# A change to a kernel

A Trainium2 kernel in raw Bass. Each change is traced through the code before it is run; then its result is given, and at the end why.

## The inputs

From the reference program:

~~~python
D_MODEL = 1024
BATCH = 1
SEQ = 512
DEPTH = 1
D_PLE = 256
HEAD_DIM = 64
ROPE_DIM = HEAD_DIM // 4
ROPE_THETA = 500000.0
N_HEADS_A = 8
N_HEADS_B = 8
WIDTH_A = N_HEADS_A * HEAD_DIM
WIDTH_B = N_HEADS_B * HEAD_DIM
N_IDX_HEADS = 8
IDX_DIM = 64
TOPK_MAX = 256
Q_BLOCK = 128
EPS = 1e-6
NEG = -1e30
SPLITS = (WIDTH_A, HEAD_DIM, HEAD_DIM, WIDTH_A,
          N_IDX_HEADS * IDX_DIM, IDX_DIM, N_IDX_HEADS,
          WIDTH_B, WIDTH_B, WIDTH_B, N_HEADS_B, WIDTH_B)
D_IN = sum(SPLITS)
DEPTH_2 = 2
GRID_W = 64
CTX_LEN = 256
D_MIX = D_MODEL
BRANCH_W = D_MIX // 2
A_HEADS = 8
A_QK = BRANCH_W // (2 * A_HEADS)
A_V = 2 * A_QK
CONV_W = 3
C_HEADS = 8
C_HEAD_DIM = BRANCH_W // C_HEADS
NA_KH = 8
NA_KW = 16
D_GROUPS = 8
D_GROUP_W = BRANCH_W // D_GROUPS
ROPE_BASE = 10000.0
N_EVEN = (DEPTH_2 + 1) // 2
N_ODD = DEPTH_2 // 2
EVEN_IN = 8 * BRANCH_W
ODD_IN = 6 * BRANCH_W
_drawn_inputs = setup_inputs
def setup_inputs(seed=0):
    out = dict(first_inputs(seed))
    for name, value in second_inputs(seed + 1).items():
        if name != "x":
            out[name + "_2"] = value
    return out
def setup_inputs(seed=0):
    import zlib
    import numpy as np
    out = dict(_drawn_inputs(seed))
    spreads = {}
    factors = {'g_post': 13.034,
     'g_ple': 17.108,
     'lam_a_2': 64.0,
     'subln_a_2': 34.301,
     'rpb_c_2': 38.17,
     'b_mod_2': 7.485,
     'norm_pre_2': 2.787,
     'norm_post_2': 3.896}
    for name, (base, spread) in spreads.items():
        noise = np.random.default_rng([zlib.crc32(name.encode()), seed]).standard_normal(out[name].shape)
        drawn = base * np.exp(spread * noise) if base else spread * noise
        out[name] = __import__('jax').numpy.asarray(drawn.astype(out[name].dtype))
    for name, factor in factors.items():
        out[name] = (out[name] * factor).astype(out[name].dtype)
    return out
~~~

## The kernel

This version passes the check below. Parts that the changes do not touch are left out, as marked.

~~~python
from contextlib import ExitStack
import numpy as np
import concourse.bass as bass
from concourse import mybir
F32 = mybir.dt.float32
F32R = mybir.dt.float32r
ALU = mybir.AluOpType
ACT = mybir.ActivationFunctionType
AX = mybir.AxisListType
P = 128
S = 512
L = 256
D = 1024
NK = D // P
ST = S // P
LT = L // P
# ... lines 17 to 24 left out
ROOM = 4
# ... lines 26 to 41 left out
WINDOW = 256
# ... lines 43 to 45 left out
UNITS = {}
_n = 0
for _name, _k in STREAM:
    UNITS[_name] = list(range(_n, _n + _k))
    _n += _k
N_UNITS = _n
GRANULES = []
# ... lines 53 to 178 left out
        self.tiles, self.keys, self.maps, self.wide = tiles, keys, maps, wide
# ... lines 180 to 188 left out
def build(nc, dram, out):
    with ExitStack() as ctx:
# ... lines 191 to 195 left out
        XH, XL = (sb(n, [P, NK, S], F32R) for n in ("x_high", "x_low"))
        CH, CL = (sb(n, [P, NK, L], F32R) for n in ("ctx_high", "ctx_low"))
# ... lines 198 to 200 left out
        BH, BL = (sb(n, [P, 4, S], F32R) for n in ("b_high", "b_low"))
# ... lines 202 to 208 left out
        TAB = sb("tables_sb", [P, 2, S])
# ... lines 210 to 216 left out
        MA = sb("merge_a", [P, NK, S])
# ... lines 218 to 224 left out
        CHA, CLA = (t[:, :, :].rearrange("p (a two) n -> p a (two n)", two=2) for t in (CH, CL))
# ... lines 226 to 234 left out
        PS = ctx.enter_context(nc.psum_tensor("psum", [P, 8 * 512], F32))
# ... lines 236 to 244 left out
        def sig(name):
            if name not in named:
                named[name] = sem(name)
            return named[name]
        def tile_in(t):
            return sig(f"x_in{t}" if t < ST else f"ctx_in{t - ST}")
        before, begun, tile_norm = {}, {}, {}
# ... lines 252 to 285 left out
        fed, ended = {"i": [], "ab": [], "n": [], "e": []}, {}
# ... lines 287 to 291 left out
        def consumed(eng, key):
            b, n = fills[key]
            eng.wait_ge(bank_free[b], n + 1)
# ... lines 295 to 308 left out
        ATT = {
# ... lines 310 to 318 left out
        def prep_of(name, pr):
            return PREPS[name] + pr
        def query_place(p):
            return QM[:, p % 4, 0, :], QM[:, p % 4, 1, :]
# ... lines 323 to 327 left out
        INDEX = [(pr, t, hh) for pr in range(HEADS // 2) for t in range(1, ST) for hh in range(2)]
# ... lines 329 to 331 left out
        EVEN = [(x, pr, t, hh) for pr in range(HEADS // 2) for x, n in ((False, LT), (True, ST))
# ... lines 333 to 346 left out
        A_QI = arena(7712, 4, S)
        A_SCW = arena(7712, 3, S)
        A_SC = arena(9760, 3, S)
# ... lines 350 to 357 left out
        ROPE_A = ([("keys", A_KF[:, 0, :], K_SWAPPED)]
                  + [(c, q[:, j, :], A_SWAPPED[:, j, :]) for c, q in (("qi", A_QI), ("qa", A_QA)) for j in range(4)])
# ... lines 360 to 372 left out
        G_CX = arena(9216, LT, D)
        G_X3N = [MA[:, 0:2, :].rearrange("p a n -> p (a n)"), arena(5120, D), TAB.rearrange("p a n -> p (a n)"),
                 MA[:, 2:4, :].rearrange("p a n -> p (a n)")]
        rows_of = lambda tiles: [tiles[:, t, :] for t in range(tiles.shape[1])]
        G_T = arena(8192, 4, S)
        E_Q = arena(0, 4, S + L)
        E_V = arena(3072, LT + ST, 512)
# ... lines 380 to 409 left out
        E_O = arena(6144, ST + LT, D)
# ... lines 411 to 413 left out
        N_V = arena(2048, ST + LT, 512)
        N_B = arena(5120, 9, WINDOW)
# ... lines 416 to 431 left out
        PAIR_BIAS = lambda h: N_B[:, 4 * (h % 2):4 * (h % 2) + 4, :].rearrange("p t n -> p (t n)")
# ... lines 433 to 435 left out
        def _(pe):
# ... lines 437 to 444 left out
            def open_two(key, b):
                open_bank(key, b)
                if count[b + 1]:
                    pe.wait_ge(bank_free[b + 1], count[b + 1])
                tied[b + 1] = (bank_free[b], count[b])
# ... lines 450 to 456 stand in the diff
                return open_bank(key, pool[0][n % len(pool[0])])
            def fills_bank(mm, key):
                mm.then_inc(bank_full[fills[key][0]], 1)
            used, tied, unit_read = [0], {}, set()
            by_k = lambda hi, lo, n: [(hi[:, k, :], lo[:, k, :]) for k in range(n)]
            X, C, B, CA = (by_k(*p) for p in ((XH, XL, NK), (CH, CL, NK), (BH, BL, 4), (CHA, CLA, 4)))
            split = lambda name: lambda k: pe.wait_ge(sig(name), k + 1)
            turned = lambda name: lambda k: consumed(pe, (name, k))
            due = []
            def tiles(chunk, k, x, c=None, part="xc"):
                units, spec = UNITS[chunk], SPEC[chunk]
                u = units[k]
                pe.wait_ge(w_hi, u + 1)
                pe.wait_ge(w_lo, u + 1)
                wh, wl = PLACE[u]
                mine = [i for i, s in enumerate(spec) if s[0][-1] in part or ("x" in part and s[0][-1] != "c")]
                gives_back = part == "xc" or u in unit_read
                unit_read.add(u)
                for i in mine:
                    kind, j, a, b = spec[i]
                    n_tiles = 2 if chunk in NARROW else len(spec)
                    key, kk = (chunk, i % n_tiles), k * len(spec) // n_tiles + i // n_tiles
                    first, last = kk == 0, kk == len(units) * len(spec) // n_tiles - 1
                    acc = next_bank(key) if first else BANK[fills[key][0]]
                    hi, lo = (c if kind.endswith("c") else x)[kk]
                    if kind == "fc":
                        one, two = slice(a, a + P), slice(a + P, b)
                        for n, (w, r) in enumerate(((wh, hi), (wh, lo), (wl, hi))):
                            pe.matmul(acc[:, 0:L], w[:, one], r, start=(first and n == 0), stop=False)
                        passes = ((wh[:, two], hi), (wh[:, two], lo), (wl[:, two], hi))
                        o = acc[:, L:2 * L]
                    elif kind == "f":
                        passes = ((wh[:, a:b], hi), (wh[:, a:b], lo), (wl[:, a:b], hi))
                        o = acc[0:b - a, :]
                    else:
                        rows = slice(P * j, P * j + P)
                        passes = ((hi[:, rows], wh[:, a:b]), (hi[:, rows], wl[:, a:b]),
                                  (lo[:, rows], wh[:, a:b]))
                        o = acc[:, 0:b - a]
                    for n, (l, r) in enumerate(passes):
                        mm = pe.matmul(o, l, r, start=(first and n == 0 and kind != "fc"),
                                       stop=(last and n == len(passes) - 1))
                    if last:
                        fills_bank(mm, key)
                        bk, n = fills[key]
                        if i == mine[-1] and gives_back:
                            unit_done[u] = (bank_full[bk], n + 1)
                    elif i == mine[-1] and gives_back:
                        used[0] += 1
                        mm.then_inc(w_used, 1)
                        unit_done[u] = (w_used, used[0])
                    yield
            def slim(chunk):
                units = UNITS[chunk]
                for part, x in enumerate((X, C)):
                    key = (chunk, part)
                    acc = open_bank(key, 6 + part)
                    for k in range(NK):
# ... lines 515 to 521 left out
                        for n, (l, r) in enumerate(((wh, hi), (wh, lo), (wl, hi))):
                            mm = pe.matmul(o, l, r, start=k == 0 and n == 0, stop=k == NK - 1 and n == 2)
                        if k == NK - 1:
# ... lines 525 to 533 left out
            def unit(chunk, k, x, c=None, part="xc"):
                for _ in tiles(chunk, k, x, c, part):
                    pass
            def stream(*chunks):
                for chunk in chunks:
                    for k in range(len(UNITS[chunk])):
                        yield from tiles(chunk, k, X)
            def feed(phase, pieces, n):
                before = set(unit_done)
                for _ in range(n):
                    next(pieces, None)
                new = set(unit_done) - before
                fed[phase].append(max(new) if new else (fed[phase] or [-1])[-1])
                for chunk, units in UNITS.items():
                    if units[-1] in new:
                        ended[chunk] = (phase, len(fed[phase]) - 1)
                while closed:
                    closed_at[closed.pop(0)] = (phase, len(fed[phase]) - 1)
# ... lines 552 to 572 left out
            def gemm(chunk, x, c=None, ready=None, midway=None, part="xc"):
                n = len(UNITS[chunk])
                for k in range(n):
                    if ready:
                        ready(k)
                    unit(chunk, k, x, c, part)
                    if chunk in GUEST and k in GUEST_AT.get(chunk, (1, 5)):
                        modulate(*GUEST[chunk], int(k > 1))
                    if k == min(3, n - 2):
                        turn_due()
                    if k == 5 and midway:
                        midway()
                if chunk in GUEST and GUEST[chunk][1] < 4:
                    due.append(GUEST[chunk])
# ... lines 587 to 621 left out
            def turn_pairs(name, src, pairs=range(NK // 2)):
                for p in pairs:
                    acc = next_bank((name, p))
                    for k in range(2):
                        for t in range(LT):
# ... lines 627 to 629 left out
            def score_pair(keys, banks, prep, t, kh, kl, more=()):
                pe.wait_ge(sig("qm"), prep + 1)
                qh, ql = (q[:, P * t:P * t + P] for q in query_place(prep))
                accs = [open_bank(key, bank)[:, 0:kh.shape[-1]] for key, bank in zip(keys, banks)]
# ... lines 634 to 643 left out
            accs = [next_bank(("xT", k)) for k in range(NK)]
            for t in range(ST):
                pe.wait_ge(sig("xn"), t + 1)
                for k in range(NK):
# ... lines 648 to 650 left out
            gemm("keys", X, ready=turned("xT"))
            gemm("qi", X)
            unit("qa", 0, X)
            unit("qa", 1, X)
# ... lines 655 to 662 left out
            for k in range(2, NK):
                unit("qa", k, X)
            pe.wait_ge(sig("ki_split"), 2)
            pool[0] = UPPER
            pieces, n_pieces = stream("qb", "kb"), 2 * 4 * NK
            for first in range(0, len(INDEX), 4):
                for i in (first, first + 2):
                    pr, t, _ = INDEX[i]
                    w = P * (t + 1)
                    b = (i + 2) % 4
                    score_pair([("i", i), ("i", i + 1)], (b, b + 1), prep_of("i", pr), t,
# ... lines 674 to 678 left out
            gemm("ga", X)
            pool[0] = (5, 6, 7, 4, 2, 3)
            gemm("gb", X)
            pool[0] = (0, 1, 2, 3, 5, 6)
            gemm("vb", X)
            def score_both(s):
# ... lines 685 to 697 left out
                accs = score_pair(keys, (s % 3, (s + 1) % 3), prep_of(name, pr), t, kh, kl, more=name == "b")
# ... lines 699 to 705 left out
            def turn_both(s):
# ... lines 707 to 710 left out
                for kt in range(ATT[name].tile(i) + 1):
                    mm = pe.transpose(acc[:, P * kt:P * kt + P], A_P[:, i % 4, P * kt:P * kt + P], ident)
                fills_bank(mm, key)
            def values_both(n):
                name, d = BOTH_DUOS[n]
# ... lines 716 to 721 stand in the diff
                    for hh in range(2):
                        head = 2 * pr + hh
                        v = A_VW[:, kt, 0:64] if name == "a" else A_VB[:, kt, 64 * head:64 * head + 64]
# ... lines 725 to 732 stand in the diff
                if s >= 8 and s % 2 == 0:
                    values_both((s - 8) // 2)
                if s < len(BOTH) and s % 2 == 0:
# ... lines 736 to 741 left out
            gemm("mb0", X)
            gemm("mb1", X)
            gemm("ba0", B, ready=split("oa_lo"))
            gemm("ba1", B)
            gemm("bb0", CA, ready=split("ob_lo"))
# ... lines 747 to 751 left out
            gemm("bb1", CA, ready=turn_input)
            gemm("wo0", X, ready=split("mrg_lo"))
# ... lines 754 to 760 left out
            by_tiles("wo1", X, guest_between("wo1"))
            gemm("ple0", B, ready=turned("pT"))
            gemm("ple1", B)
            def behind(name, src, turning, summing, done):
                def ready(k):
                    if k in (1, 2):
                        pool[0] = turning
                        turns(name, ST, src, range(2 * k + 2, 2 * k + 4))
                        pool[0] = summing
                    done(k)
                return ready
# ... lines 772 to 775 left out
            gemm("pg0", X, ready=behind("x1T", rows_of(M_X), (4, 5), pool[0], turned("x1T")))
            pe.wait_ge(sig("cn"), LT)
# ... lines 778 to 786 left out
            by_tiles("pg1", X, last_pair)
            def gate_rows(layer, parts=(4, 5)):
                for i in parts:
                    consumed(pe, (f"mod{layer}_{i}", 0))
# ... lines 791 to 795 left out
            pe.wait_ge(sig("cT_lo"), NK // 2)
            pool[0] = (5, 7)
            for k in range(NK):
                unit("e_q", k, X, C, "c")
# ... lines 800 to 802 left out
            for k in range(4):
                unit("e_k", k, X, C, "c")
# ... lines 805 to 808 left out
            for k in range(4, NK):
                unit("e_k", k, X, C, "c")
            pool[0] = (5, 7, 1, 2)
            gemm("e_q", X, C, ready=behind("x2T", G_XN, (3, 0), pool[0], split("x2T_lo")), part="x")
            pool[0] = (3, 0, 4, 6)
            gemm("e_k", X, C, part="x")
            for k in range(NK):
                pool[0] = (5, 7, 1, 2, 4, 6)
                unit("e_v", k, X, C)
# ... lines 818 to 831 left out
            def turn_even(s, c):
# ... lines 833 to 835 left out
                for kt in range(c, min(keys_of(s) // P, c + 4)):
                    mm = pe.transpose(acc[:, P * (kt - c):P * (kt - c) + P], map_place(s, 0)[:, P * kt:P * kt + P], ident)
                fills_bank(mm, key)
            def values_even(d):
# ... lines 840 to 843 left out
                if d == 0:
                    for i in range(ST + LT):
# ... lines 846 to 848 left out
                for kt in range(n):
                    for hh in range(2):
                        head = 2 * pr + hh
                        mm = pe.matmul(acc[64 * hh:64 * hh + 64, 0:P], E_V[:, kt, 64 * head:64 * head + 64],
                                       E_PT[:, 2 * (d % 2) + hh, P * kt:P * kt + P], start=kt == 0, stop=kt == n - 1)
# ... lines 854 to 867 left out
            unit("gc", 0, X, C)
            turn_even(n - 3, 4)
            unit("gc", 1, X, C)
            turn_even(n - 2, 0)
            values_even(n // 2 - 2)
            unit("gc", 2, X, C)
            turn_even(n - 2, 4)
            unit("gc", 3, X, C)
            turn_even(n - 1, 0)
            unit("gc", 4, X, C)
            turn_even(n - 1, 4)
            for k in range(5, NK):
                unit("gc", k, X, C)
                if k == 5:
                    values_even(n // 2 - 1)
                if k >= 5:
                    for i in range(2 * (k - 5), 2 * (k - 5) + 2):
                        pe.wait_ge(sig("sq"), i + 1)
# ... lines 886 to 895 stand in the diff
                    gate_rows(0, (5,))
# ... lines 897 to 935 stand in the diff
                keys = [("n", "S", 2 * d + hh) for hh in range(2)]
                accs = [open_bank(key, 2 * (d % 2) + hh) for hh, key in enumerate(keys)]
                qh, ql = (q[:, P * t:P * t + P] for q in query_place(prep_of("n", pr)))
# ... lines 939 to 948 left out
                qm_last[prep_of("n", pr)] = keys[-1]
# ... lines 950 to 957 left out
                    mm = pe.transpose(acc[:, P * n:P * n + P], p[:, P * n:P * n + P], ident)
                fills_bank(mm, key)
            def values_near(d):
# ... lines 961 to 966 stand in the diff
                acc = open_bank(key, 5)
                for n, v in enumerate(near_values(t)):
                    for hh in range(2):
# ... lines 970 to 986 left out
            gemm("ud", X)
            gate_rows(1)
            gemm("dft", B, ready=turned("ud"))
# ... lines 990 to 995 left out
            mixed = [(KH[:, k, 0:S], KL[:, k, 0:S]) for k in range(4)] + X[4:]
            gemm("oo0", mixed, ready=split("nix_lo"))
            for t in range(ST):
                rows = slice(P * t, P * t + P)
                acc = next_bank(("oo1", t))
                for k, u in enumerate(UNITS["oo1"]):
# ... lines 1002 to 1005 left out
                    for n, (l, w) in enumerate(((hi, wh), (hi, wl), (lo, wh))):
                        mm = pe.matmul(acc[:, :], l[:, rows], w, start=k == 0 and n == 0, stop=k == NK - 1 and n == 2)
# ... lines 1008 to 1011 left out
        def _(pool):
            def low_weights(first, last):
                for u in range(first, last + 1):
# ... lines 1015 to 1018 left out
                    pool.tensor_tensor(PLACE[u][1], RAW[:, g % 2, u % 4, :],
                                       PLACE[u][0].bitcast(F32), ALU.subtract).then_inc(w_lo, 1)
            def low_query(name, pr):
                p = prep_of(name, pr)
                high, out = query_place(p)
                pool.wait_ge(sig("qm_hi"), p + 1)
                pool.wait_ge(sig("qm"), p)
                pool.tensor_tensor(out, QUERIES[name][:, pr, :], high.bitcast(F32), ALU.subtract).then_inc(sig("qm"), 1)
            at = UNITS["gb"][-1] + ROOM
            low_weights(0, at - 1)
            low_query("a", 0)
            low_weights(at, UNITS["vb"][-1] + ROOM - 1)
            at = UNITS["vb"][-1] + ROOM
            for s in range(len(BOTH)):
# ... lines 1033 to 1035 left out
                if s:
                    low_weights(at, fed["ab"][s - 1] + ROOM)
                    at = max(at, fed["ab"][s - 1] + ROOM + 1)
            low_weights(at, UNITS["ub_0"][-1])
            at = UNITS["ub_0"][-1] + 1
            for s in range(len(EVEN)):
# ... lines 1042 to 1045 left out
                low_weights(at, fed["e"][2 * s + 1] + ROOM)
                at = max(at, fed["e"][2 * s + 1] + ROOM + 1)
            last = UNITS["n_v"][-1] + ROOM - 1
            low_weights(at, UNITS["n_v"][1])
            low_query("n", 0)
            low_weights(UNITS["n_v"][2], last)
            at = last + 1
            for s in range(ATT["n"].steps):
                if s % 8 == 2 and s // 8 < 3:
                    low_query("n", s // 8 + 1)
                if s:
                    low_weights(at, fed["n"][s - 1] + ROOM)
                    at = max(at, fed["n"][s - 1] + ROOM + 1)
# ... lines 1059 to 1061 left out
        def _(sp):
# ... lines 1063 to 1117 left out
            for g in range(N_GRANULES):
# ... lines 1119 to 1146 left out
                elif g >= 2:
                    _, mod, half = GRANULES[g - 2]
# ... lines 1149 to 1161 left out
        def _(act):
            at = [0]
            def high(upto):
                while at[0] <= min(upto, N_UNITS - 1):
                    u = at[0]
                    g = granule_of(u)
                    if u % 4 == 0:
                        act.wait_ge(raw_in[g % 2], 16 * (g // 2 + 1))
                    if before_in_place[u] is not None:
                        act.wait_ge(*unit_done[before_in_place[u]])
                    act.copy(PLACE[u][0], RAW[:, g % 2, u % 4, :]).then_inc(w_hi, 1)
                    at[0] += 1
            def ahead(chunk):
                high(UNITS[chunk][-1] + ROOM - 1)
            def link(ins):
                n = act_step[0] = act_step[0] + 1
                ins.then_inc(sig("act_step"), 1)
                act.wait_ge(sig("act_step"), n)
            act_step = [0]
            def rms(name, n, src, ready, junk, c=SSQ, each=False):
                squares_summed, b = stage("squares_summed", name, n)
                for t in range(n):
                    ready(t)
# ... lines 1185 to 1204 left out
            def guest_rows(host):
                layer, i = GUEST[host]
                key = (f"mod{layer}_{i}", 0)
# ... lines 1208 to 1217 left out
            def prep(name, pr, q):
                p = prep_of(name, pr)
                if place_before(name, p) is not None:
                    filled(act, qm_last[place_before(name, p)])
                act.copy(query_place(p)[0], q).then_inc(sig("qm_hi"), 1)
# ... lines 1223 to 1231 left out
            for k in range(NK):
                if k < ROOM:
# ... lines 1234 to 1249 left out
            link(act.activation(W1, Z, ACT.Abs))
# ... lines 1251 to 1256 left out
            for hh in range(2):
                act.copy(CT[64 * hh:64 * hh + HEADS, :], A_F[0:HEADS, 1, :]).then_inc(sig("ct_hi"), 1)
            def prep_i(pr):
# ... lines 1260 to 1268 stand in the diff
                if c == "qi":
                    high(UNITS["qa"][5])
                    act.wait_ge(sig("rope_a_out"), 1)
# ... lines 1272 to 1277 left out
            def prep_b(pr):
                consumed(act, ("qb", pr))
                prep("b", pr, A_QB[:, pr, :])
            for n, i in enumerate(INDEX_SUMS):
                pr, t, hh = INDEX[i]
# ... lines 1283 to 1290 stand in the diff
                frees(act.activation(A_R[:, n % 2, 0:w], ps[:, 0:w], ACT.Relu), ("i", i))
                if ended["qb"] == ("i", n - 1):
                    for j in range(4):
                        ps = filled(act, ("qb", j))
                        frees(act.activation(A_QB[:, j, :], ps[:, :], ACT.Copy, scale=0.125), ("qb", j))
# ... lines 1296 to 1306 left out
            ahead("vb")
            for t in range(ST):
                ps = filled(act, ("vb", t))
                frees(act.copy(A_VB[:, t, :], ps[:, :]), ("vb", t))
            guest_rows("vb")
# ... lines 1312 to 1352 left out
            for s in range(len(BOTH) + 8):
# ... lines 1354 to 1362 left out
                if 1 <= s <= len(BOTH):
                    high(fed["ab"][s - 1] + ROOM)
# ... lines 1365 to 1369 left out
            next_unit = UNITS["mb0"][0] + ROOM
# ... lines 1371 to 1378 left out
            for j in range(NK):
# ... lines 1380 to 1439 left out
            rms("cx", LT, lambda t: G_CX[:, t, :], lambda t: act.wait_ge(sig(f"ctx_in{t}"), 16), M_JUNK, c=8)
# ... lines 1441 to 1528 left out
            def values_even(d):
                x, pr, t, _ = EVEN[2 * d]
# ... lines 1531 to 1542 left out
            for s in range(n):
# ... lines 1544 to 1551 left out
                if s:
                    fed_even(s - 1)
                    high(fed["e"][2 * s - 1] + ROOM)
            gate_units = UNITS["gc"]
            turned_even(n - 3, 0)
            high(fed["e"][2 * n - 1] + ROOM)
            turned_even(n - 3, 4)
            high(gate_units[0] + ROOM)
            turned_even(n - 2, 0)
            values_even(n // 2 - 2)
            high(gate_units[1] + ROOM)
            turned_even(n - 2, 4)
            high(gate_units[2] + ROOM)
            turned_even(n - 1, 0)
            high(gate_units[3] + ROOM)
# ... lines 1567 to 1571 left out
            high(gate_units[3] + ROOM)
            for n, i in enumerate(SIX):
                ps = filled(act, ("ms", i))
                frees(act.activation(E_RS[:, i, :], ps[:, :], ACT.Ln, bias=col("eps"), scale=1.0 / 64), ("ms", i))
                if n % 2:
                    high(gate_units[4 + n // 2] + ROOM)
# ... lines 1578 to 1583 left out
            def high_mixed(gated, his, tiles):
                for n, i in enumerate(SIX):
                    act.wait_ge(sig(gated), n + 1)
                    act.copy(his[i], tiles[i]).then_inc(sig("mix_hi"), 1)
                    if gated == "gc_g" and n % 3 == 2:
                        high(UNITS["e_ga"][1 + n // 3] + ROOM)
# ... lines 1590 to 1594 left out
            high(UNITS["e_ga"][0] + ROOM)
            high_mixed("gc_g", [BH[:, j, :] for j in range(4)] + [KH[:, 2 * p:2 * p + 2, 0:L] for p in range(2)], six_of(E_Y))
            ahead("e_ga")
            high(UNITS["eo0"][3])
            gates("e_ga", "e_ga_g", "gc_g")
            high_mixed("e_ga_g", [XH[:, j, :] for j in range(4)] + [CH[:, 2 * p:2 * p + 2, :] for p in range(2)], six_of(E_Q))
            high(UNITS["eo0"][0] + ROOM)
# ... lines 1602 to 1606 left out
            def mixed_out(c, tiles):
                for t in tiles:
# ... lines 1609 to 1616 left out
            def x3_ready(t):
# ... lines 1618 to 1620 left out
                if n < ST + LT:
# ... lines 1622 to 1632 left out
            high(UNITS["n_q"][3])
            mixed_out(0, range(ST, ST + LT))
            high(UNITS["n_q"][-1])
            act.wait_ge(sig("x3_out"), 16 * ST)
            affine_split("x3T", lambda: mixed_out(1, range(ST, ST + LT)))
            def context_out(t):
                e_ready(ST + t)
# ... lines 1640 to 1646 stand in the diff
            ahead("n_q")
            for i in range(4):
                ps = filled(act, ("n_q", i))
                frees(act.activation(N_QT[:, i, :], ps[:, :], ACT.Copy, scale=0.125), ("n_q", i))
            ahead("n_k")
            for i in range(6):
                ps = filled(act, ("n_k", i))
# ... lines 1654 to 1656 left out
            guest_rows("n_k")
            def prep_n(pr):
                consumed(act, ("n_q", pr))
                prep("n", pr, N_QT[:, pr, :])
            prep_n(0)
            ahead("n_v")
            for t in range(ST):
                ps = filled(act, ("n_v", t))
                frees(act.copy(N_V[:, t, :], ps[:, :]), ("n_v", t))
# ... lines 1666 to 1674 left out
            def between(n):
                t, lower = divmod(n, 2)
                of, to = (slice(0, 64), slice(64, P)) if lower else (slice(64, P), slice(0, 64))
                consumed(act, ("n_v", t + lower))
# ... lines 1679 to 1699 left out
            for s in range(steps + 6):
# ... lines 1701 to 1703 left out
                if s:
                    high(fed["n"][s - 1] + ROOM)
# ... lines 1706 to 1735 left out
            for j in range(4):
                ps = filled(act, ("fmix", j))
                act.copy(N_ODD[:, j, 0:HALF - 1], ps[:, HALF + 1:S]).then_inc(sig("odd_out"), 1)
            high(UNITS["oo0"][3])
# ... lines 1740 to 1745 stand in the diff
            act.dma_start(N_QT[:, 0:2, :].rearrange("p a n -> p (a n)"), columns_of(dram["x3"], 3)).then_inc(sig("x_in3"), 16)
            high(UNITS["oo1"][-1])
            for t in range(ST):
                ps = filled(act, ("oo0", t))
                act.activation(M_JUNK[:, 0:512], ps[:, :], ACT.Square, accum_out=scr(SSQ + t)).then_inc(sig("out_squared"), 1)
                act.wait_ge(sig("out_squared"), t + 1)
            link(act.activation(scr(SSQ, ST), scr(SSQ, ST), ACT.Identity, bias=col("eps"), scale=1.0 / D))
            act.activation(scr(95), scr(95), ACT.Sqrt)
            for t in range(ST):
                ps = filled(act, ("oo1", t))
                act.activation(M_JUNK[:, 0:512], ps[:, :], ACT.Square, accum_out=scr(8 + t)).then_inc(sig("out_squared"), 1)
                act.wait_ge(sig("out_squared"), ST + t + 1)
# ... lines 1758 to 1762 left out
        def _(dve):
            dve_step = [0]
            def link(ins):
                dve_step[0] += 1
                ins.then_inc(sig("dve_step"), 1)
                dve.wait_ge(sig("dve_step"), dve_step[0])
            def root_of(name, n, t, c=SSQ):
                root_made, b = stage("root_made", name, n)
                dve.wait_ge(root_made, b + t + 1)
                link(dve.reciprocal(scr(c + t), scr(c + t)))
            def rms(name, n, c=SSQ):
                root_made, b = stage("root_made", name, 1)
                dve.wait_ge(root_made, b + 1)
                link(dve.reciprocal(scr(c, n), scr(c, n)))
# ... lines 1777 to 1781 left out
            def tile_root(name, t, c):
                dve.wait_ge(sig("tile_root"), tile_norm[name, t])
                link(dve.reciprocal(scr(c + t), scr(c + t)))
# ... lines 1785 to 1797 left out
            def low(out, x, hi, hi_name, n):
                dve.wait_ge(sig(hi_name), n)
                return dve.tensor_tensor(out, x, hi.bitcast(F32), ALU.subtract)
# ... lines 1801 to 1809 left out
            for k in range(NK):
                ps = filled(dve, ("xT", k))
                dve.wait_ge(sig("xT_hi"), k + 1)
                frees(dve.scalar_tensor_tensor(XL[:, k, :], ps[:, :], col("g_pre", k), XH[:, k, :].bitcast(F32),
                                               ALU.mult, ALU.subtract), ("xT", k))
            link(dve.memset(MX[:, :, :], 0.0))
# ... lines 1816 to 1821 left out
            link(dve.tensor_tensor(lam4[:, :, 0, :], lam4[:, :, 0, :], lam4[:, :, 1, :], ALU.mult))
            dve.tensor_reduce(scr(80, 2), lam4[:, :, 0, :], AX.X, ALU.add).then_inc(sig("lam_dot"), 1)
# ... lines 1824 to 1827 left out
            link(dve.memset(W2, 1.0))
            dve.wait_ge(sig("lam_exp"), 1)
            link(dve.tensor_tensor(scr(82), scr(81), scr(80), ALU.subtract))
            link(dve.tensor_scalar(scr(82), scr(82), -LAM_INIT, None, ALU.add))
            link(dve.tensor_scalar(scr(83), col("subln"), 1.0 - LAM_INIT, None, ALU.mult))
# ... lines 1833 to 1836 left out
            link(dve.scalar_tensor_tensor(Z, Z, 0.0, W1, ALU.min, ALU.subtract))
            dve.tensor_tensor_scan(W1, W2, Z, 0.0, ALU.mult, ALU.subtract).then_inc(sig("f_sum"), 1)
            dve.wait_ge(sig("ct_clear"), 1)
            dve.wait_ge(sig("ct_hi"), 1)
            for hh in range(2):
                dve.tensor_tensor(CT[64 * hh + 32:64 * hh + 32 + HEADS, :], W1, CT[0:HEADS, :].bitcast(F32), ALU.subtract)\
# ... lines 1843 to 1856 left out
            def rope_a(i):
# ... lines 1858 to 1860 left out
                yield
                dve.tensor_tensor(swapped, swapped, TAB[:, 1, :], ALU.mult).then_inc(sig("rope_a_part"), 1)
                yield
# ... lines 1864 to 1872 stand in the diff
                    frees(dve.tensor_scalar(A_WI, ps[:, :, 8:16], IDX_SCALE, None, ALU.mult), ("vw", 0))
                    consumed(dve, ("vw", 0))
                if i == 1:
                    for n, (k, own) in enumerate(KEY_HALVES):
# ... lines 1877 to 1889 stand in the diff
                if n % 6 == 0 and pr + 1 < HEADS // 2:
                    prep_i(pr + 1)
                consumed(dve, ("i", i))
# ... lines 1893 to 1895 left out
                else:
                    dve.wait_ge(sig("idx_sum"), summed[t] + 1)
                    ins = dve.scalar_tensor_tensor(acc, r, A_WI[:, t, h:h + 1], acc, ALU.mult, ALU.add)
# ... lines 1899 to 1917 left out
            def modulation(layer, parts, rows=None):
# ... lines 1919 to 1935 left out
                if 3 in parts:
# ... lines 1937 to 1939 left out
                    link(dve.scalar_tensor_tensor(MC[:, layer, 8:16, :], MC[:, layer, 8:16, :], 1.0,
                                                  COLS[:, a:b].unsqueeze(2).broadcast_to((P, 8, 2)), ALU.add, ALU.mult))
            link(dve.tensor_scalar(A_MASK[:, 0:P], square("causal"), -1.0, None, ALU.mult))
            tiles = [(t, P * (t + 1), A_SC[:, t - 1, 0:P * (t + 1)], A_SCW[:, t - 1, 0:P * (t + 1)],
                      scr(TOP8 + 8 * (t - 1), 8)) for t in range(1, ST)]
            for t, w, sc, work, best in tiles:
                turn_of(t, dve.tensor_tensor(sc[:, P * t:w], sc[:, P * t:w], square("causal"), ALU.add))
            for n in range(TOPK // 8):
                for t, w, sc, work, best in tiles:
                    tile_ready(t)
                    turn_of(t, dve.max(best, work if n else sc))
                for t, w, sc, work, best in tiles:
# ... lines 1952 to 1957 left out
            for t, w, sc, work, best in tiles:
                tile_ready(t)
                link(dve.tensor_scalar(A_MASK[:, mask_at(t):mask_at(t) + w], work, TAKEN / 2, -NEG, ALU.is_gt, ALU.mult))
# ... lines 1961 to 1980 left out
            def max_b(i, t, m):
                ps = filled(dve, ("b", "S", i, 0))
                dve.tensor_reduce(scr(NEGMAX + i % 4), ps[:, 0:P * (t + 1)], AX.X, ALU.max, negate=True)\
# ... lines 1984 to 2154 left out
            def fed_even(s):
                for key, (_, f) in closed_at.items():
# ... lines 2157 to 2183 left out
            for i in SIX:
                pairs, own = ((i,), range(LT, LT + ST)) if i < 4 else ((2 * i - 8, 2 * i - 7), range(LT))
                for pr in pairs:
                    for t in own:
                        consumed(dve, ("e", "O", (LT + ST) * pr + t))
                dve.tensor_tensor(squares_of[i], values[i], values[i], ALU.mult).then_inc(sig("sq"), 1)
            def gates(chunk, name, tiles):
                for n, i in enumerate(SIX):
                    dve.wait_ge(sig(f"{name}_sig"), n + 1)
                    ps = filled(dve, (chunk, i))
                    frees(dve.tensor_tensor(tiles[i], tiles[i], ps[:, :] if i < 4 else pair(ps), ALU.mult), (chunk, i))
                for n, i in enumerate(SIX):
                    consumed(dve, (chunk, i))
                    gt = E_G[:, n, :]
                    dve.tensor_tensor(tiles[i], tiles[i], gt if i < 4 else pair(gt), ALU.mult).then_inc(sig(name), 1)
            def low_mixed(lows, his, tiles, before):
                for n, i in enumerate(SIX):
                    low(lows[i], tiles[i], his[i], "mix_hi", before + n + 1).then_inc(sig("mix_lo"), 1)
# ... lines 2202 to 2213 left out
            gates("e_ga", "e_ga_g", values)
# ... lines 2215 to 2217 left out
            def x3_normed(t):
                tile_root("x3", t, 0)
                dve.tensor_scalar(G_X3N[t], E_O[:, t, :], scr(t), None, ALU.mult).then_inc(sig("x3n"), 1)
# ... lines 2221 to 2228 left out
            def add_all(name, first, n):
                x3_normed = normed_out(name, n, lambda t: E_O[:, first + t, :], "c3n" if first else "x3n",
                                       lambda t: E_O[:, first + t, :] if first else G_X3N[t], c=first)
# ... lines 2232 to 2239 left out
            affine_split("x3T", 1)
            weigh("eo_c", LT, lambda t: E_O[:, ST + t, :], lambda t: E_ROW[:, 1, :])
            rms("eo_c", LT, c=ST)
            add_all("x3_c", ST, LT)
            affine_pairs("c3T", 1)
            for i in range(6):
                ps = filled(dve, ("n_k", i))
# ... lines 2247 to 2253 stand in the diff
            def max_n(i, t):
                hh, pr = i % 2, i // (2 * ST)
                key, p = ("n", "S", i), N_P[i % 4]
# ... lines 2257 to 2261 left out
                bias = N_B[:, block:9:8 - block, :]
# ... lines 2263 to 2266 left out
            def norm_n(i, t):
                dve.wait_ge(sig("n_exp"), i + 1)
                link(dve.reciprocal(scr(RINV + i % 4), scr(ROWSUM + i % 4)))
# ... lines 2270 to 2290 left out
            for j in range(4):
                dve.wait_ge(sig("gn_sig"), j + 1)
                link(dve.tensor_tensor(N_G[:, j, :], N_G[:, j, :], MA[:, j, :], ALU.mult))
# ... lines 2294 to 2304 left out
            for j in range(4):
# ... lines 2306 to 2310 left out
                frees(dve.tensor_tensor(whole[:, HALF + 1:S], even[:, HALF - 1:0:-1], odd[:, HALF - 2::-1], ALU.subtract),
# ... lines 2312 to 2321 left out
            for t in range(ST):
                ps = filled(dve, ("oo0", t))
                dve.wait_ge(sig("out_squared"), t + 1)
                link(dve.tensor_tensor(N_O[:, t, 0:512], ps[:, :], N_ROW[:, 0:512], ALU.mult))
# ... lines 2326 to 2332 stand in the diff
                link(dve.reciprocal(scr(8 + t), scr(8 + t)))
                for part in (slice(0, 512), slice(512, D)):
                    dve.scalar_tensor_tensor(N_O[:, t, part], N_O[:, t, part], scr(8 + t), x[:, part], ALU.mult, ALU.add)\
# ... lines 2336 to 2349 left out
~~~

## The check

Each version is built for the chip and then run in the instruction-level simulator with its race detector on. The run must end, and the outputs must be finite and agree with the reference within bounds. A version can fail by a data race, a semaphore race, a deadlock, NaN or inf, wrong values, a read of memory that it has not written, or a refusal by the build. The simulator fills memory that was never written with NaN and refuses most reads of bytes that still belong to an earlier tile. The race detector takes semaphore waits and drains, with what follows from them, as order. Queue order serves between TensorE's matmuls and transposes, except in the row-tile case below; on another engine it does not order a compute instruction's write after an earlier compute instruction's read, whatever the distance. It also counts as data races, when nothing orders them, two engines on one PSUM bank and 32-partition quadrant, reads included; two matmuls from different row tiles of one tiling mode into one bank and quadrant; and two Pool instructions in which different Q7 cores both read or both write the same 16 partitions, the cores being counted from each operand's start partition. A wait on an engine's compute instruction covers its earlier compute instructions. Most reads of SBUF or PSUM bytes last written under another tensor's name are refused, padding included.

## Change 1, to the kernel above

~~~diff
--- before.py
+++ after.py
@@ -450,7 +450,7 @@
                 return PS[:, 512 * b:512 * b + 1024]
             ALL, LOWER, UPPER, LAST = tuple(range(8)), tuple(range(4)), tuple(range(4, 8)), (6, 7)
             APART_E = (0, 1, 2, 3, 6, 7)
-            GATED, MEANS = (0, 1, 6, 2, 3, 7), (4, 5)
+            MEANS, GATED = (3, 7), (4, 5, 0, 1, 6, 2)
             pool = [ALL]
             def next_bank(key):
                 n = turn[pool[0]] = turn.get(pool[0], -1) + 1
@@ -716,6 +716,9 @@
                 pr, t = ATT[name].duos[d]
                 for hh in range(2):
                     consumed(pe, (name, "T", 2 * d + hh, 0))
+                if (name, d) == ("b", 0):
+                    for kt in range(ST):
+                        consumed(pe, ("vb", kt))
                 key = (name, "O", d)
                 acc = open_bank(key, 5)
                 for kt in range(t + 1):
@@ -725,8 +728,6 @@
                         mm = pe.matmul(acc[64 * hh:64 * hh + 64, 0:P], v,
                                        A_PT[:, 2 * (d % 2) + hh, P * kt:P * kt + P], start=kt == 0, stop=kt == t)
                 fills_bank(mm, key)
-            for t in range(ST):
-                consumed(pe, ("vb", t))
             pool[0] = LAST
             pieces = stream(*NARROW)
             for s in range(len(BOTH) + 7):
@@ -886,10 +887,13 @@
                         key = ("ms", SIX[i])
                         acc = open_bank(key, 4 + i % 2)
                         fills_bank(pe.matmul(acc[:, :], square("ones_blk"), E_SQ[:, SIX[i], :], start=True, stop=True), key)
+            pool[0] = GATED
+            for _ in zip(tiles("e_ga", 0, X, C), tiles("e_ga", 1, X, C)):
+                pass
             pool[0] = MEANS
             gate_rows(0, (4,))
             pool[0] = GATED
-            for k in range(NK):
+            for k in range(2, NK):
                 unit("e_ga", k, X, C)
                 if k == 4:
                     pool[0] = MEANS
@@ -897,39 +901,37 @@
                     pool[0] = GATED
             mixed = [(BH[:, k, :], BL[:, k, :]) for k in range(4)] + X[:4]
             mixed_c = [(KH[:, k, 0:L], KL[:, k, 0:L]) for k in range(4)] + C[:4]
-            pool[0] = (4, 5, 0, 1, 3)
+            pool[0] = (3, 7, 4, 5, 6)
             gemm("eo0", mixed, mixed_c, ready=lambda k: pe.wait_ge(sig("mix_lo"), 3 * (k // 2) + 3), part="x")
-            pool[0] = (6, 2, 7, 3, 0)
+            pool[0] = (0, 1, 2, 6, 4)
             by_tiles("eo1", mixed, guest_between("eo1"), gives_back=False)
-            pool[0] = (4, 5)
+            pool[0] = (3, 7)
             for k in range(NK):
                 unit("eo0", k, mixed, mixed_c, "c")
-            pool[0] = (1, 0)
+            pool[0] = (5, 4)
             for k in range(4):
                 unit("eo1", k, mixed, mixed_c, "c")
             pe.wait_ge(sig("x3n"), ST)
-            pool[0] = (6, 2, 7, 3)
+            pool[0] = (0, 1, 2, 6)
             turns("x3T", ST, G_X3N, range(4))
-            pool[0] = (1, 0)
+            pool[0] = (5, 4)
             for k in range(4, NK):
                 unit("eo1", k, mixed, mixed_c, "c")
             def turn_context():
                 pe.wait_ge(sig("c3n"), LT)
-                pool[0] = (1, 0, 7, 3)
+                pool[0] = (5, 4, 2, 6)
                 turn_pairs("c3T", E_O[:, ST:, :])
-                pool[0] = (4, 5, 6, 2)
-            pool[0] = (4, 5, 6, 2)
-            gemm("n_q", X, ready=behind("x3T", G_X3N, (7, 3), pool[0], split("x3T_lo")), midway=turn_context)
+                pool[0] = (3, 7, 0, 1)
+            pool[0] = (3, 7, 0, 1)
+            gemm("n_q", X, ready=behind("x3T", G_X3N, (2, 6), pool[0], split("x3T_lo")), midway=turn_context)
             pe.wait_ge(sig("c3T_lo"), NK // 2)
-            pool[0] = (1, 0, 7, 3, 4, 5, 6)
+            pool[0] = (5, 4, 2, 6, 3, 7, 0)
             gemm("n_k", X, C)
-            pool[0] = (2, 1, 0, 7, 3, 4)
+            pool[0] = (1, 5, 4, 2, 6, 3)
             gemm("n_v", X, C)
             pool[0] = ALL
             for i in range(6):
                 consumed(pe, ("n_k", i))
-            for i in range(ST + LT):
-                consumed(pe, ("n_v", i))
             def score_near(d):
                 pr, t = ATT["n"].duos[d]
                 pe.wait_ge(sig("qm"), prep_of("n", pr) + 1)
@@ -961,6 +963,9 @@
                 pr, t = ATT["n"].duos[d]
                 for hh in range(2):
                     consumed(pe, ("n", "T", 2 * d + hh))
+                if d == 0:
+                    for i in range(ST + LT):
+                        consumed(pe, ("n_v", i))
                 if d == 1:
                     pe.wait_ge(sig("v_between"), 6)
                 key = ("n", "O", d)
@@ -1260,9 +1265,10 @@
                 act.wait_ge(sig("rope_a_out"), 2 + pr)
                 prep("i", pr, A_QI[:, pr, :])
             for c, q, scale in (("qi", A_QI, 1.0), ("qa", A_QA, -0.125)):
+                if c == "qa":
+                    high(UNITS["qb"][0])
+                    prep_i(0)
                 ahead(c)
-                if c == "qa":
-                    prep_i(0)
                 for j in range(4):
                     ps = filled(act, (c, j))
                     frees(act.activation(q[:, j, :], ps[:, :], ACT.Copy, scale=scale), (c, j))
@@ -1283,8 +1289,8 @@
                 w = P * (t + 1)
                 if n % 6 == 0 and pr + 1 < HEADS // 2:
                     prep_i(pr + 1)
-                if n:
-                    high(fed["i"][n - 1] + ROOM)
+                if n >= 3:
+                    high(fed["i"][n - 3] + ROOM)
                 ps = filled(act, ("i", i))
                 if n >= 2:
                     act.wait_ge(sig("idx_sum"), n - 1)
@@ -1640,7 +1646,9 @@
             def context_summed(t):
                 act.wait_ge(sig("x3"), ST + t + 1)
             rms("eo_c", LT, lambda t: E_O[:, ST + t, :], context_out, M_JUNK, c=ST)
+            high(UNITS["n_k"][1])
             rms("x3_c", LT, lambda t: E_O[:, ST + t, :], context_summed, M_JUNK, c=ST, each=True)
+            high(UNITS["n_k"][3])
             affine_pairs("c3T")
             for h in range(2):
                 act.dma_start(PAIR_BIAS(h), dram["bias"][h]).then_inc(sig(f"bias_in{h}"), 16)
@@ -1740,6 +1748,8 @@
             for j in range(4):
                 act.wait_ge(sig("fmix_g"), j + 1)
                 act.copy(XH[:, 4 + j, :], N_Y[:, j, :]).then_inc(sig("nix_hi"), 1)
+                if j:
+                    high(UNITS["oo0"][3 + j])
             act.wait_ge(sig("nix_lo"), 8)
             for t in range(3):
                 act.dma_start(N_X[:, t, :], columns_of(dram["x3"], t)).then_inc(sig(f"x_in{t}"), 16)
@@ -1864,9 +1874,16 @@
                 dve.wait_ge(sig("rope_a_part"), 2 * i + 2)
                 dve.tensor_tensor(q, q, swapped, ALU.add).then_inc(sig("rope_a_out"), 1)
                 yield
+            def prep_i(pr):
+                p = prep_of("i", pr)
+                high, out = query_place(p)
+                dve.wait_ge(sig("qm_hi"), p + 1)
+                dve.tensor_tensor(out, A_QI[:, pr, :], high.bitcast(F32), ALU.subtract).then_inc(sig("qm"), 1)
             for i in range(5):
                 for _ in rope_a(i):
                     pass
+                if i == 3:
+                    prep_i(0)
                 if i == 0:
                     ps = filled(dve, ("vw", 0)).rearrange("p (t n) -> p t n", t=ST)
                     link(dve.tensor_copy(A_VW[:, :, 0:64], ps[:, :, 16:80]))
@@ -1877,13 +1894,7 @@
                         for m, rows in enumerate((own, half_of(1) if own == half_of(0) else half_of(0))):
                             low(BL[rows, k, :], A_KF[own, 0, :], BH[own, k, :], "ki_hi", 2 * n + m + 1)\
                                 .then_inc(sig("ki_split"), 1)
-            def prep_i(pr):
-                p = prep_of("i", pr)
-                high, out = query_place(p)
-                dve.wait_ge(sig("qm_hi"), p + 1)
-                dve.tensor_tensor(out, A_QI[:, pr, :], high.bitcast(F32), ALU.subtract).then_inc(sig("qm"), 1)
             summed, query_ropes = {}, (part for i in range(5, 9) for part in rope_a(i))
-            prep_i(0)
             for n, i in enumerate(INDEX_SUMS):
                 pr, t, hh = INDEX[i]
                 h, w = 2 * pr + hh, P * (t + 1)
@@ -2247,7 +2258,7 @@
                 p = slice(2 * (i - 4), 2 * (i - 4) + 2)
                 part = (slice(None), i, slice(0, S)) if i < 4 else (slice(None), p, slice(S, S + L))
                 frees(low(KL[part], ps if i < 4 else pair(ps), KH[part], "nk_hi", i + 1), ("n_k", i))
-            dve.memset(N_B[:, 8, :], 0.0)
+            link(dve.memset(N_B[:, 8, :], 0.0))
             for t in range(LT):
                 ps = filled(dve, ("n_v", ST + t))
                 frees(dve.tensor_copy(N_V[:, ST + t, :], ps[:, :]), ("n_v", ST + t))
@@ -2326,7 +2337,6 @@
             for t in range(ST):
                 x = N_X[:, t, :] if t < 3 else N_QT[:, 0:2, :].rearrange("p a n -> p (a n)")
                 ps = filled(dve, ("oo1", t))
-                dve.wait_ge(sig("out_squared"), ST + t + 1)
                 link(dve.tensor_tensor(N_O[:, t, 512:], ps[:, :], N_ROW[:, 512:], ALU.mult))
                 dve.wait_ge(sig(f"x_in{t}"), 64)
                 dve.wait_ge(sig("out_root"), t + 1)
~~~

### Trace

1. Inventory, in diff order.
- `MEANS`/`GATED`: PSUM banks (3,7) and (4,5,0,1,6,2).
- `values_both`: the four `("vb", kt)` waits move to duo ("b",0); the block before the loop goes.
- `e_ga`: units 0 and 1 are zipped ahead of `gate_rows(0,(4,))`; the loop starts at 2.
- `eo0` to `n_v`: pools relabelled. The `n_v` waits move into `values_near` d=0.
- ACT: `high(UNITS["qb"][0])` and `prep_i(0)` come before `ahead("qa")`.
- ACT index loop: `high(fed["i"][n-3]+ROOM)` from n=3.
- ACT: `high` of `n_k[1]` and `n_k[3]`; `high(UNITS["oo0"][3+j])`.
- DVE: `prep_i` is defined earlier, and called after `rope_a(3)`.
- DVE: `memset(N_B[:,8,:])` gets a link.
- DVE: `dve.wait_ge(sig("out_squared"), ST + t + 1)` removed from the `oo1` loop.

2. Bank relabelling. The old-to-new map is 4→3, 5→7, 6→0, 2→1, 7→2, 3→6, 0→4, 1→5. Old `eo0` (4,5,0,1,3) gives (3,7,4,5,6), as printed. `eo1` (6,2,7,3,0) gives (0,1,2,6,4). `n_k` (1,0,7,3,4,5,6) gives (5,4,2,6,3,7,0). `n_v` (2,1,0,7,3,4) gives (1,5,4,2,6,3). GATED and MEANS follow the same map. At the entry, the "ms" sums used banks 4 and 5, now the first of GATED; `next_bank` ends in `open_bank`, whose body is unprinted, but its sibling `open_two` shows the shape `pe.wait_ge(bank_free[..], count[..])`. The Ln activations on ACT release "ms" through `frees`, without needing `e_ga`.

3. Zip of `e_ga` 0 and 1. Does a generator end early or a bank get used before it opens? Unit 0 item i runs first and opens its key with kk=0; unit 1 item i then reads `BANK[fills[key][0]]`. Both have equal item counts, and when the first generator ends, the second already stands after its last `yield`, with nothing left to issue. ACT has issued highs to `gate_units[6]+4`, which is the third `e_ga` unit if `gc` has its eight units followed directly by `e_ga`. The pair has its weights.

4. Moved `vb` waits. The "a" values read `A_VW[:, kt, 0:64]`; only the "b" branch reads `A_VB`. The four waits now stand before the first "b" matmul, provided duo 0 comes first in that name's sequence, and later ones follow in TensorE program order. Banks are still claimed through `open_bank(key, 5)`. Likewise `N_V` is read only in `values_near`, and d=0 now waits all six `n_v` keys before its matmuls. Both reads remain covered.

5. `prep_i(0)`. ACT waits `rope_a_out` ≥ 2, which DVE supplies at `rope_a(1)`; it then increments `qm_hi`. DVE waits `qm_hi` ≥ 1 after `rope_a(3)`. Can DVE wait on something ACT gives only later? Ropes 1 to 4 use qi, copied in ACT's c="qi" trip, before `prep_i`. ACT's added `high(qb[0])` needs an earlier unit finished; if `qb` follows `qa` in a ring of four, that is `qa[4]`, which PE reaches without any `qm`: `for k in range(2, NK): unit("qa", k, X)` precedes the scores. Lines 655-662 are left out. No cycle in what is printed.

6. `fed["i"][n-3]`. The feed is 64 pieces over 24 index items, about 2.67 pieces each, four pieces per unit. `ahead("qa")` gives qb[0..2] under the same stream order. At n=2 PE has needed at most about 6 pieces, within qb[1]. At n=3, fed[0] may be -1, so nothing new is loaded; 8 pieces need qb[0] and qb[1] only. At a middle trip, ACT offers fed[n-3]+4 while PE needs about fed[n-1]+1; two items advance under two units, so it holds. The exact feed split is left out (674-678).

7. Extra highs. `n_k[1]` needs `n_q[1]`; that unit precedes the midway `turn_context`. `n_k[3]` needs `n_q[3]`, also ahead of `turn_context`, which waits `c3n`; ACT issues its context roots in `rms("x3_c", ...)` before that high, so DVE can produce `c3n`. But the c3T turns need banks 5,4,2,6. These held eo1's context parts and x3T, whose readers belong to the stages ahead. `oo0[4..6]` need `oo0[0..2]`, gated by `nix_lo` ≥ 1 to 3; the KH part of `mixed` comes first, and its producers are partly left out. No deadlock follows from printed lines.

8. The added link after the memset only delays DVE until its own increment arrives; it cannot wait on another engine.

9. The removed wait. ACT in the last loop:
`ps = filled(act, ("oo1", t))`, then `act.activation(M_JUNK[:, 0:512], ps[:, :], ACT.Square, ...).then_inc(sig("out_squared"), 1)`.
DVE: `ps = filled(dve, ("oo1", t))`, then `link(dve.tensor_tensor(N_O[:, t, 512:], ps[:, :], N_ROW[:, 512:], ALU.mult))`.
Both read the whole [128, 512] bank of `("oo1", t)`, all four quadrants. `filled` waits for the matmul's `bank_full`; both engines can pass it at the same count. Is something else between them?

10. Trip t=0. DVE's last waits before the read are the `oo0` loop's `out_squared` ≥ 1 to 4, then `bank_full`. ACT's square of oo1 tile 0 makes `out_squared` 5, formerly awaited as ST+0+1=5. `dve.wait_ge(sig("out_root"), t + 1)` comes after the PSUM read, so it orders the scaling only. In the other direction, ACT would have to wait for the DVE read; between its `filled` and its Square no wait on `dve_step` is printed, and `link` in ACT waits `act_step`.

11. Middle trip t=1: DVE has waited `out_root` ≥ 1. Could that cover ACT's square of tile 1? Lines 1758-1762 are left out. If the roots were all made after the loop, later trips could be covered; but t=0 has passed no `out_root` wait. Trip t=3 is in the same position as t=1. So at least t=0 is open.

12. Is read against read harmless? The Trainium skill's PSUM page says that ScalarE-read with VectorE-read on one bank and 32-partition quadrant raises PSUM_COLLISION and mostly returns wrong data; the engines must be kept apart by bank and quadrant. The check counts such reads as races too. The retained wait in the `oo0` loop serves this purpose, and its `oo1` twin has gone.

13. Weighing. The certain fault is step 9: ACT's Square and DVE's multiply on the bank of `("oo1", 0)` have no order, whatever the timing. The uncertain places are the early highs, where omitted lines could hide a cycle, but the printed dependencies close. The forecast is a data race in PSUM during the output stage.

Verdict before the run: it fails with a data race (chance of passing: 5 in 100).

### Result

The version failed with a data race.

~~~text
PsumBankConflict: PSUM bank conflict (core 0): Activation READ(psum) and the earlier DVE READ(psum) both use PSUM bank 2, partitions 0-31, and nothing orders them: the earlier instruction is DVE instruction #1233 and engine Activation is only synchronized with DVE instructions through #1228.
Prior Instruction I-15616 : DVE TensorTensor wait:S[bank_full2]>=112 out=[dt.float32@arena_set+8704:[[13072, 128], [1, 512]]] in=[dt.float32@psum_set+1024:[[4096, 128], [1, 512]], dt.float32@gate_rows_set+512:[[1024, 128], [1, 512]]] op=AluOpType.mult  update:S[dve_step]++1
Current Instruction I-12828 : ACT Activation wait:S[bank_full2]>=112 out=[dt.float32r@q_masked_set:[[4096, 128], [1, 512]], dt.float32@small_set+8:[[96, 128], [1, 1]]] in=[dt.float32@psum_set+1024:[[4096, 128], [1, 512]], 0, 1, 0] func=ActivationFunctionType.Square  update:S[out_squared]++1
~~~

## Trying a fix

Step 9 of the trace found this fault. The message ties it to PSUM bank 2, partitions 0-31: DVE #1233 reads it after `bank_full2` >= 112, ACT's Square after the same count, and ACT is synchronized with DVE only through #1228. The removed `out_squared` wait kept them apart.

~~~diff
--- before.py
+++ after.py
@@ -2338,4 +2338,5 @@
                 x = N_X[:, t, :] if t < 3 else N_QT[:, 0:2, :].rearrange("p a n -> p (a n)")
                 ps = filled(dve, ("oo1", t))
+                dve.wait_ge(sig("out_squared"), ST + t + 1)
                 link(dve.tensor_tensor(N_O[:, t, 512:], ps[:, :], N_ROW[:, 512:], ALU.mult))
                 dve.wait_ge(sig(f"x_in{t}"), 64)
~~~

The restored wait is for 5 to 8 of `out_squared`, one count per Square of `oo0` and `oo1`, so each DVE multiply follows ACT's read of the same bank. ACT's printed Square waits for nothing DVE does later in that trip, so no cycle is added. The remaining risk is a second fault among the relabelled banks, the early `high` calls or the moved waits; the run reached the output stage, which speaks against a deadlock there. Chance of passing: 92 in 100.

The patched version passed the check.

The run confirms that the restored wait, for 5 to 8 of `out_squared`, closes the conflict and that nothing hidden behind it fails the check; the patched version was not run on a chip. The patch cures the fault and undoes only that one line of the change. It gives up the overlap of ACT's and DVE's reads of each `oo1` bank. The `oo0` loop keeps its own wait, so it needs no mending.

## Why change 1 failed

The rule is stated in the check and in the Trainium skill's PSUM page: two engines on one bank and 32-partition quadrant must be kept apart, reads included. Before the change, DVE's wait for ACT's Square in each `oo1` trip protected these reads.

A chip would be harmed if the reads overlap: colliding readers mostly get wrong data. This kernel on a chip: not run.

The trace in hindsight. The verdict before the run was right. Steps 9, 10 and 12 decided it: same bank, no order in either direction at t=0, and reads count.

Step 10 is false in one detail: "DVE's last waits before the read are the `oo0` loop's `out_squared` ≥ 1 to 4, then `bank_full`". After `out_squared` ≥ 4 the `oo0` multiply's `link` also waits on `dve_step`, before `bank_full`. That is DVE's own counter, so the conclusion stands.

Step 4 says that `N_V` is read only in `values_near`, which the print does not support: ACT's `between` also waits `consumed(act, ("n_v", t + lower))`, its body is left out, and PE waits `v_between` at d=1. Step 11 left the later trips open because the lines that raise `out_root` are left out; the message settles only t=0.

Steps 2, 3, 5, 6 and 7 leaned on left-out lines or an assumed unit ring and feed split. The patched version keeps those edits and passed, so their doubts about the early `high` calls and moved banks are settled for this check.

To carry over. When a change removes a wait between two engines that access one PSUM bank and 32-partition quadrant, even if both only read, look for another order between the two accesses in either direction. A shared wait for the matmul gives none, and a wait that stands after an engine's access does not put that access behind the other engine's.
